# A change to a kernel

A Trainium2 kernel in Tile. Each change is traced through the code before it is run; then its result is given, and at the end why.

## The inputs

From the reference program:

~~~python
D_MODEL = 1024
BATCH = 1
SEQ = 256
DEPTH = 2
MEM_LEN = 256
ROPE_THETA = 500000.0
Q_BLOCK = 128
MLA_HEADS = 8
MLA_NOPE = 64
MLA_ROPE = 32
MLA_V = 64
MLA_Q_LORA = 384
MLA_KV_LORA = 256
DIFF_HEADS = 8
DIFF_D = 64
DIFF_ROT = DIFF_D // 4
MEM_HEADS = 4
MEM_HD = 128
N_BRANCH = 3
D_FF = 4 * D_MODEL
DEEPNORM_ALPHA = (2 * DEPTH) ** 0.25
DEEPNORM_BETA = (8 * DEPTH) ** -0.25
LN_EPS = 1e-5
MLA_OUT = MLA_HEADS * MLA_V
DIFF_QK = DIFF_HEADS * 2 * DIFF_D
DIFF_OUT = DIFF_HEADS * 2 * DIFF_D
MEM_OUT = MEM_HEADS * MEM_HD
BRANCH_W = MLA_OUT + DIFF_OUT + MEM_OUT
IN_SIZES = (MLA_Q_LORA, MLA_KV_LORA, MLA_ROPE, DIFF_QK, DIFF_QK, DIFF_OUT, MEM_OUT, N_BRANCH * D_MODEL)
N_IN = sum(IN_SIZES)
F32 = jnp.float32
PLE_DIM = 256
EPS = 1e-6
NEG = -1e30
TINY = 1e-30
SSD_W = D_MODEL
SSD_HEAD_DIM = 64
SSD_H = SSD_W // SSD_HEAD_DIM
SSD_G = 2
SSD_HG = SSD_H // SSD_G
SSD_N = 128
SSD_CONV = 5
SSD_XBC = SSD_W + 2 * SSD_G * SSD_N
SSD_CHUNK = 64
HG_W = D_MODEL
HG_HEAD_DIM = 128
def setup_inputs(seed=0):
    out = dict(first_inputs(seed))
    for name, value in second_inputs(seed + 1).items():
        if name != "x":
            out[name + "_2"] = value
    return out
def setup_inputs(seed=0):
    import zlib
    import numpy as np
    out = dict(_drawn_inputs(seed))
    spreads = {}
    factors = {'b_gate': 8.0,
     'mla_q_norm': 8.0,
     'mla_kv_norm': 8.0,
     'diff_subln': 5.19,
     'ssd_conv_b_2': 2.705,
     'ssd_d_2': 8.0,
     'ssd_norm_g_2': 4.259,
     'hg_lb_raw_2': 6.239,
     'hg_norm_g_2': 7.315,
     'ml_i_bias_2': 8.0,
     'ml_norm_g_2': 8.0,
     'norm_ffn_g_2': 3.172,
     'ffn_conv_b_2': 3.162,
     'final_norm_g_2': 2.755}
    for name, (base, spread) in spreads.items():
        noise = np.random.default_rng([zlib.crc32(name.encode()), seed]).standard_normal(out[name].shape)
        drawn = base * np.exp(spread * noise) if base else spread * noise
        out[name] = jnp.asarray(drawn.astype(out[name].dtype))
    for name, factor in factors.items():
        out[name] = (out[name] * factor).astype(out[name].dtype)
    return out
~~~

## The kernel

This version passes the check below. Parts that the changes do not touch are left out, as marked.

~~~python
import math
from contextlib import ExitStack
import numpy as np
import concourse.bass as bass
import concourse.tile as tile
from concourse import mybir
F32 = mybir.dt.float32
F32R = mybir.dt.float32r
BF16 = mybir.dt.bfloat16
I32 = mybir.dt.int32
AF = mybir.ActivationFunctionType
ALU = mybir.AluOpType
AX = mybir.AxisListType
PSUM = bass.MemoryType.PSUM
ADD, SUB, MUL, MAX, MIN = ALU.add, ALU.subtract, ALU.mult, ALU.max, ALU.min
P = 128
S = 256
D = 1024
DEPTH = 2
LN_EPS = 1e-5
EPS = 1e-6
TINY = 1e-30
ALPHA = (2 * DEPTH) ** 0.25
THETA = 500000.0
# ... lines 25 to 30 stand in the diff
C_U = 128
C_ONE = 256
C_L = 384
C_INVM = 512
C_INVD = 528
# ... lines 36 to 43 stand in the diff
    c[:, C_ID:C_ID + P] = np.eye(P)
    c[:, C_U:C_U + P] = i[:, None] <= i[None, :]
    c[:, C_ONE:C_ONE + P] = 1.0
    c[:, C_EPS] = EPS
    c[:, C_L:C_L + P] = i[:, None] >= i[None, :]
    c[:, C_INVM:C_INVM + 16] = THETA ** (-np.arange(0, 32, 2) / 32.0)
    c[:, C_INVD:C_INVD + 8] = THETA ** (-np.arange(0, 16, 2) / 16.0)
    c[:, C_HPI] = math.pi / 2
    s, t = i[:, None] % 32, np.arange(32)[None, :]
    c[:, C_MASK:C_MASK + 32] = s == t
# ... lines 54 to 60 stand in the diff
        self.parts, self.per = parts, per
    def __getitem__(self, key):
        p, k, *rest = key
        if isinstance(k, slice):
# ... lines 65 to 67 left out
            k, part = slice(a % n, (b - 1) % n + 1), self.parts[a // n]
        else:
            k, part = k % self.per, self.parts[k // self.per]
        return part[(p, k, *rest)]
class Kern:
    def __init__(self, ctx, tc, a, out, dbg=None):
# ... lines 74 to 76 left out
        self.V, self.A, self.T, self.G = nc.vector, nc.scalar, nc.tensor, nc.gpsimd
        pool = lambda n, b, **k: ctx.enter_context(tc.tile_pool(name=n, bufs=b, **k))
        self.pc = pool("const", 1)
        self.pw = pool("wgt", 2)
        self.pb = pool("big", 1)
        self.pm = pool("mid", 2)
        self.pt = pool("tiny", 4)
# ... lines 84 to 90 stand in the diff
        self.consts()
    def nm(self, n):
        self.nid += 1
        return f"{n}_{self.nid}"
    def slot(self, shape, dt=F32):
        assert int(np.prod(shape)) <= SLOT
        t = self.pb.tile([P, SLOT], dt, tag="s4", name=self.nm("s4"), bufs=self.nslot)
# ... lines 98 to 102 left out
    def tok(self, *shape):
        return Cat([self.slot((1,) + shape) for _ in range(2)], 1)
    def shape(self, t, shape):
        n = int(np.prod(shape))
        v = t[:, :n]
        if len(shape) == 2:
            v = v.rearrange("p (a b) -> p a b", a=shape[0])
# ... lines 110 to 121 stand in the diff
        return self.shape(t, shape)
    def pmm(self, shape):
        return self.psum("mm", shape, 3)
    def ptp(self, shape):
        return self.psum("tp", shape, 3)
    def ppo(self, shape):
        return self.psum("po", shape, 2)
    def dump(self, name, src):
        if name in self.dbg:
            if isinstance(src, tuple):
                for k in (0, 4):
                    self.nc.sync.dma_start(out=self.dbg[name][:, k:k + 4], in_=src[0][:, k:k + 4].bitcast(F32))
            else:
                self.nc.sync.dma_start(out=self.dbg[name], in_=src)
    def consts(self):
        nc, V = self.nc, self.V
        c = self.pc.tile([P, C_N], F32, name="cst")
        with self.tc.high_priority(20 * AHEAD):
            nc.sync.dma_start(out=c[:, :P], in_=self.a["consts"][:, :P])
        nc.sync.dma_start(out=c[:, P:], in_=self.a["consts"][:, P:])
# ... lines 142 to 155 stand in the diff
    def unit(self, parts, kt, n):
        if self.early:
            what, hl = self.early.pop(0)
            assert what == (str(parts), kt, n)
# ... lines 160 to 162 left out
        with self.tc.high_priority(AHEAD):
            for k in range(0, kt, per):
                m = min(per, kt - k)
                raw, h, l = (self.shape(self.pw.tile([P, 1024], dt, tag=tag, name=self.nm(tag), bufs=b), (m, n))
# ... lines 167 to 172 left out
                i.append(self.A.copy(out=h, in_=raw))
                i.append(self.V.tensor_tensor(out=l, in0=raw, in1=h.bitcast(F32), op=SUB))
                hs.append(h)
                ls.append(l)
        h, l = Cat(hs, per), Cat(ls, per)
        if self.fence:
            last = self.fence.pop(0)
            for n, x in enumerate(i):
# ... lines 181 to 183 left out
    def prefetch(self, parts, kt, n):
        with self.tc.high_priority(4 * AHEAD):
            self.early.append(((str(parts), kt, n), self.unit(parts, kt, n)))
    def mm(self, **k):
        return self.T.matmul(**k)
# ... lines 189 to 191 left out
        self.tc.add_manual_dep(ins.ins, after.ins.name, NOSYNC, reason="order")
    def dense_b(self, x, w, evac):
# ... lines 194 to 199 left out
        for c0 in range(0, n, step):
            cw = min(step, n - c0)
            h, l = self.unit(parts or [w[:, c0:c0 + cw]], nk, cw)
            for j in range(0, cw, 256):
# ... lines 204 to 206 left out
                for i in range(m):
                    o = j + i * P
                    for k in range(nk):
                        for q, (wt, xt) in enumerate(((h, xh), (h, xl), (l, xh))):
                            self.mm(out=ps[:tw, i], lhsT=wt[:, k, o:o + tw], rhs=xt[:, k],
                                          start=k == 0 and q == 0, stop=k == nk - 1 and q == 2)
                evac((c0 + j) // P, m, ps)
            yield
    def dense_a(self, x, cols, evac, last=False, first=False, then=None):
        xh, xl = x
        for ci, w in enumerate(cols):
# ... lines 218 to 222 left out
            tail = 2 if (last and ci == len(cols) - 1 or first and ci == 0) and len(starts) > 1 else 1
            groups = [[k0] for k0 in starts[:-tail]] + [starts[-tail:]]
            for group in groups:
                wts = [self.unit([w[k0 * P:min(nk, k0 + ku) * P]], min(ku, nk - k0), width) for k0 in group]
                if then is not None and ci == len(cols) - 1 and group[-1] == starts[-1]:
                    then()
                for tt in range(2):
                    for k0, (h, l) in zip(group, wts):
                        for k in range(k0, min(nk, k0 + ku)):
                            for q, (xt, wt) in enumerate(((xh, h), (xl, h), (xh, l))):
                                self.mm(out=pss[tt], lhsT=xt[:, k, tt * P:(tt + 1) * P], rhs=wt[:, k - k0],
# ... lines 234 to 236 left out
                yield
# ... lines 238 to 243 left out
    def mix(self, main, side, rate, rest=True):
        due, live = 0.0, True
        for _ in main:
            due += rate
            while live and due >= 1:
                due -= 1
                live = next(side, self) is not self
        if rest:
            self.run(side)
    def pipe(self, gens):
# ... lines 254 to 256 left out
        while live or more:
# ... lines 258 to 261 left out
            yield
    def weave(self, *gens):
        live = list(gens)
        while live:
            for g in list(live):
                if next(g, self) is self:
                    live.remove(g)
                else:
                    yield
    def seq(self, *gens):
        for g in gens:
            yield from g
    def split(self, xh, xl, src, scale=None):
        if scale is None:
            return (self.A.copy(out=xh, in_=src),
                    self.V.tensor_tensor(out=xl, in0=src, in1=xh.bitcast(F32), op=SUB))
        else:
            self.A.mul(out=xh, in_=src, mul=scale)
            self.V.scalar_tensor_tensor(out=xl, in0=src, scalar=scale, in1=xh.bitcast(F32), op0=MUL, op1=SUB)
    def copy(self, out, in_):
        self.evn += 1
        if self.evn % 2:
            self.V.tensor_copy(out=out, in_=in_)
        else:
            self.A.copy(out=out, in_=in_)
    def to_ch(self, block, nk, evac, tts=(0, 1), w=P):
        for tt in tts:
            for k0 in range(0, nk, 4):
                n = min(4, nk - k0)
                ps = self.ptp((n, P))
                for k in range(n):
                    self.tr(out=ps[:w, k], in_=block(tt, k0 + k), identity=self.ident)
                evac(tt, k0, n, ps[:w])
    def rsqrt(self, out, x, scale, eps, add=None):
        V = self.V
        n = x.shape[1]
        v, y, t = self.tiny((n,)), self.tiny((n,)), self.tiny((n,))
        V.tensor_scalar(out=v, in0=x, scalar1=-0.5 * scale, scalar2=-0.5 * eps if add is None else add, op0=MUL, op1=ADD)
        i = self.tiny((n,), I32)
        V.tensor_scalar(out=i, in0=v.bitcast(I32), scalar1=0x7FFFFFFF, scalar2=1, op0=ALU.bitwise_and,
                        op1=ALU.arith_shift_right)
        V.tensor_scalar(out=y.bitcast(I32), in0=i, scalar1=-1, scalar2=0x5F3759DF - 0x400000, op0=MUL, op1=ADD)
# ... lines 304 to 308 left out
            else:
                V.tensor_tensor(out=t, in0=y, in1=y, op=MUL)
                V.tensor_tensor(out=t, in0=t, in1=v, op=MUL)
                V.scalar_tensor_tensor(out=o, in0=t, scalar=1.5, in1=y, op0=ADD, op1=MUL)
# ... lines 313 to 319 stand in the diff
            self.nc.sync.dma_start(out=r[o:o + n], in_=v.rearrange("(n p) -> n p", p=P))
            offs.append((o, n))
            o += n
        ps = self.ptp((P,))
        self.tr(out=ps[:, :rows], in_=r[:rows], identity=self.ident[:rows, :rows])
        c = self.pc.tile([P, P], F32, tag="pcol" + tag, name=self.nm("pcol"), bufs=2)
        self.V.tensor_copy(out=c[:, :rows], in_=ps[:, :rows])
        return [c[:, o:o + n] for o, n in offs]
    def row_bc(self, vec):
        t = self.slot((D,))
        self.nc.sync.dma_start(out=t, in_=vec.rearrange("(o n) -> o n", o=1).broadcast_to([P, D]))
        return t
    def rope_tables(self):
        nc, V, A = self.nc, self.V, self.A
        n = 24
        pi = self.tiny((2,), I32)
        nc.sync.dma_start(out=pi, in_=self.a["positions"].rearrange("b (t p) -> p (b t)", p=P), allow_slow_non_contiguous=True)
        pf = self.tiny((2,))
        V.tensor_copy(out=pf, in_=pi)
        ang, k, r = (self.s2((2, n)) for _ in range(3))
        for tt in range(2):
            V.tensor_scalar(out=ang[:, tt], in0=self.c[:, C_INVM:C_INVM + n], scalar1=pf[:, tt:tt + 1], scalar2=None, op0=MUL)
        mg = 1.5 * 2.0 ** 23
        V.tensor_scalar(out=k, in0=ang, scalar1=1.0 / (2 * math.pi), scalar2=mg, op0=MUL, op1=ADD)
        V.tensor_scalar(out=k, in0=k, scalar1=mg, scalar2=None, op0=SUB)
        c1, c2 = 6.28125, 0.0019350051879882812
        c3 = 2 * math.pi - c1 - c2
        for q, cc in enumerate((c1, c2, c3)):
            V.scalar_tensor_tensor(out=r, in0=k, scalar=-cc, in1=ang if q == 0 else r, op0=MUL, op1=ADD)
        lim = 3.1415925
        V.tensor_scalar(out=r, in0=r, scalar1=lim, scalar2=-lim, op0=MIN, op1=MAX)
        sn, cs = self.s2((2, n)), self.s2((2, n))
        A.activation(out=sn, in_=r, func=AF.Sin)
        A.activation(out=r, in_=r, func=AF.Abs)
        A.activation(out=cs, in_=r, func=AF.Sin, scale=-1.0, bias=self.c[:, C_HPI:C_HPI + 1])
        self.rope = {}
        for half, o in ((16, 0), (8, 16)):
            t = self.pc.tile([P, 2, 2, 2, half], F32, name=f"rope{half}")
# ... lines 358 to 361 left out
    def rotate(self, x, tt, half):
        V = self.V
# ... lines 364 to 368 left out
        V.tensor_tensor(out=tf, in0=xr, in1=c.rearrange("p a b -> p (a b)").unsqueeze(1).to_broadcast([P, g, 2 * half]), op=MUL)
        for i in range(2):
            V.tensor_tensor(out=u[:, :, i], in0=x[:, :, (1 - i) * half:(2 - i) * half],
                            in1=s[:, i].unsqueeze(1).to_broadcast([P, g, half]), op=MUL)
        V.tensor_tensor(out=xr, in0=tf, in1=u.rearrange("p g a b -> p g (a b)"), op=ADD)
    def exps(self, sc, scale):
        m = sc.shape[1]
        mx, sm, r = self.tiny((m,)), self.tiny((m,)), self.tiny((m,))
        self.V.reduce_max(out=mx, in_=sc, axis=AX.X)
        self.V.tensor_scalar(out=mx, in0=mx, scalar1=-scale, scalar2=None, op0=MUL)
        e = self.s2((m, S))
        for i in range(m):
            self.A.activation(out=e[:, i], in_=sc[:, i], func=AF.Exp, bias=mx[:, i:i + 1], scale=scale,
                              accum_out=sm[:, i:i + 1])
        self.V.reciprocal(out=r, in_=sm)
        return e, r
    def pt_of(self, e):
        ps = self.ptp((2, S))
        for qt in range(2):
            for kt in range(2):
                self.tr(out=ps[:, kt, qt * P:(qt + 1) * P], in_=e[:, qt, kt * P:(kt + 1) * P], identity=self.ident)
        pT = self.s2((2, S))
        self.copy(pT, ps)
        return pT
    def scores(self, *pairs):
        scs = [self.ptp((2, S)) for _ in pairs]
        for qt in range(2):
            for sc, (q, k) in zip(scs, pairs):
                self.mm(out=sc[:, qt], lhsT=q[:, qt * P:(qt + 1) * P], rhs=k, start=True, stop=True)
        return scs
    def values(self, po, pT, v):
        for qt in range(2):
            for kt in range(2):
                self.mm(out=po[qt], lhsT=pT[:, kt, qt * P:(qt + 1) * P], rhs=v[kt], start=kt == 0, stop=kt == 1)
    def mem_kv(self, l):
# ... lines 404 to 407 left out
        return (self.dense_b(self.memT, w[:, :512], lambda j, m, ps: self.copy(kT[:, j:j + m], ps)),
                self.dense_a(self.memT, self.chunks(w[:, 512:]), lambda ci, tt, ps: self.copy(v[:, tt], ps), first=True))
    def load_ch(self, src, nk=8):
        t = self.tok(nk * P)
        for tt in range(2):
            self.nc.sync.dma_start(out=t[:, tt], in_=src[tt * P:(tt + 1) * P])
# ... lines 414 to 416 left out
    def splitter(self, x, ends=None):
        def evac(tt, k0, n, ps):
            hh, ll = (t[:, k0:k0 + n, tt * P:(tt + 1) * P] for t in x)
            i = self.split(hh, ll, ps)
            if ends is not None:
                ends.append(i)
        return evac
    def affine(self, xT, g, b, ends):
        def evac(tt, k0, n, ps):
            t = self.s2((n, P))
            hh, ll = (q[:, k0:k0 + n, tt * P:(tt + 1) * P] for q in xT)
            for k in range(n):
                c = slice(k0 + k, k0 + k + 1)
# ... lines 430 to 437 left out
        V, A = self.V, self.A
# ... lines 439 to 450 left out
        for tt in range(2):
# ... lines 452 to 455 left out
        V = self.V
        mv, rs = self.tiny((2,)), self.tiny((1,))
        V.bn_aggr(out=mv, in_=st[tt])
# ... lines 459 to 463 left out
    def first_layer(self, l, x, xT, last, filler):
        nc, V, A, T, a = self.nc, self.V, self.A, self.T, self.a
# ... lines 466 to 470 left out
        V.tensor_scalar(out=bg, in0=bg, scalar1=0.5, scalar2=None, op0=MUL)
        V.tensor_scalar(out=sub, in0=sub, scalar1=1.0 - lam0, scalar2=None, op0=MUL)
# ... lines 473 to 478 left out
        A.activation(out=lr, in_=lr, func=AF.Exp)
        nlam = self.pc.tile([P, 1], F32, tag="nlam", name=self.nm("nlam"), bufs=2)
        V.tensor_tensor(out=nlam, in0=lr[:, 1:2], in1=lr[:, 0:1], op=SUB)
        V.tensor_scalar(out=nlam, in0=nlam, scalar1=-lam0, scalar2=None, op0=ADD)
# ... lines 483 to 516 left out
        c0, cols = 640, []
# ... lines 518 to 535 left out
        for tt in range(2):
# ... lines 537 to 545 left out
        def plain(heads, q, k, v, width, scale, out):
            po = [self.ppo((heads, width)) for _ in range(2)]
# ... lines 548 to 560 left out
        def diff():
            po = [None]
# ... lines 563 to 580 left out
        def diff_norm():
            for qt in range(2):
                ms, rd = self.tiny((8,)), self.tiny((8,))
# ... lines 584 to 636 left out
        rows = [self.row_bc(a[n][l]) for n in ("ln1_g", "ln1_b")]
# ... lines 638 to 644 left out
        self.layernorm(r, st, x1, x1T, (g1, b1), rows)
# ... lines 646 to 663 left out
        r2, st = self.tok(D), stats()
# ... lines 665 to 667 left out
        rows = [self.row_bc(a[n][l]) for n in ("ln2_g", "ln2_b")]
        x2 = self.tok(D)
        if last:
            ms = self.s2((2, 2), tag="ms", bufs=2)
            def rest(tt):
                self.last_norm(r2, st, x2, rows, ms, tt)
# ... lines 674 to 676 left out
        self.layernorm(r2, st, x2, x2T, (g2, b2), rows)
        for tt in range(2):
# ... lines 679 to 681 left out
        V = self.V
# ... lines 683 to 690 left out
    def rms_ch(self, h, ms, g, rest=None, split=True):
        V, A = self.V, self.A
        uT = self.pair(8)
        ends = []
        with self.tc.high_priority(3 * AHEAD):
            hn = self.tok(D) if g is not None else h
            evac = self.affine(uT, g, None, ends) if g is not None else self.splitter(uT, ends)
            block = lambda tt, k: hn[:, tt, k * P:(k + 1) * P]
            for tt in range(2):
                if rest is not None:
                    rest(tt)
                if g is not None:
                    c0, rs = self.tiny((1,)), self.tiny((1,))
                    V.tensor_scalar(out=c0, in0=ms[:, tt, 0:1], scalar1=-0.5 / D, scalar2=-0.5 * EPS, op0=MUL, op1=ADD)
                    self.rsqrt(rs, ms[:, tt, 1:2], 1.0 / D, None, c0)
                    for c in (slice(0, 512), slice(512, D)):
# ... lines 707 to 714 left out
        self.A.activation(out=self.s2((512,)), in_=h[:, tt, ci * 512:(ci + 1) * 512], func=AF.Square,
                          accum_out=ms[:, tt, ci:ci + 1])
    def conv(self, y, ps, taps, bias):
        V, A = self.V, self.A
# ... lines 719 to 721 left out
        for i in range(m):
            A.activation(out=y[:, i], in_=ps[:, i], func=AF.Identity, scale=w[i][c], bias=bias(i))
# ... lines 724 to 732 left out
    def silu2(self, out, x, t=None):
        if t is None:
            t = self.s2(x.shape[1:])
        self.A.activation(out=t, in_=x, func=AF.Tanh, scale=0.5)
        self.V.scalar_tensor_tensor(out=out, in0=t, scalar=1.0, in1=x, op0=ADD, op1=MUL)
    def rows(self, src, add=None):
        T = self.T
        ps = self.ptp((S,))
        for d, w, tri, t0 in ((0, self.UW, self.U, 0), (32, self.LW, self.L, 1)):
            o = ps[d:d + 32]
            t1 = 1 - t0
            self.mm(out=o, lhsT=src[:, t0, d:d + 32], rhs=w, start=True, stop=False)
            if add is not None:
                for t in range(2):
                    self.mm(out=o[:, t * P:(t + 1) * P], lhsT=add[:, t, d:d + 32], rhs=self.ident, start=False, stop=False)
            self.mm(out=o[:, t1 * P:(t1 + 1) * P], lhsT=src[:, t1, d:d + 32], rhs=tri, start=False, stop=True)
        r = self.s2((S,), tag="rows", bufs=2)
        self.V.tensor_copy(out=r[:64], in_=ps[:64])
        return r
    def rows_tok(self, r):
# ... lines 753 to 782 stand in the diff
        flat = lambda v: v.rearrange("a b -> (a b)")
        nmix, cw, cbias, sng, hng, mng, nffn = self.params(
            [a["norm_mix_g_2"][l], flat(a["ssd_conv_w_2"][l]), a["ssd_conv_b_2"][l], a["ssd_norm_g_2"][l],
             a["hg_norm_g_2"][l], a["ml_norm_g_2"][l], a["norm_ffn_g_2"][l]], "a")
        fw = a["ffn_conv_w_2"][l]
        cols = [fw[0], fw[1]] + ([flat(a["hg_lb_raw_2"][i]) for i in range(DEPTH)] if l else [])
        f0, f1, *lbr = self.params(cols, "b")
        f2, fb = self.params([fw[2], a["ffn_conv_b_2"][l]], "c")
        sb = self.pc.tile([P, 96], F32, tag="sbias", name=self.nm("sbias"), bufs=2)
        for o, v in ((0, flat(a["ssd_dt_bias_2"][l])), (32, flat(a["ml_f_bias_2"][l])), (48, flat(a["ml_i_bias_2"][l])),
                     (64, flat(a["ssd_a_log_2"][l]))):
            n = v.shape[0]
            nc.sync.dma_start(out=sb[:, o:o + n], in_=v.rearrange("(o n) -> o n", o=1).broadcast_to([P, n]))
        dsk = self.pc.tile([P, 8], F32, tag="dsk", name=self.nm("dsk"), bufs=2)
        dv_ = a["ssd_d_2"][l].rearrange("(k two) -> two k", two=2)
        for i in range(2):
            nc.sync.dma_start(out=dsk[i * 64:(i + 1) * 64], in_=dv_[i:i + 1].broadcast_to([64, 8]), allow_slow_non_contiguous=True)
        V.tensor_scalar(out=dsk, in0=dsk, scalar1=0.5, scalar2=None, op0=MUL)
        for g_, c_ in ((sng, 0.5), (hng, 0.25), (mng, 0.5)):
            V.tensor_scalar(out=g_, in0=g_, scalar1=c_, scalar2=None, op0=MUL)
        if l:
            lb = self.pc.tile([P, 4, 16], F32, tag="lb", name=self.nm("lb"), bufs=2)
            mx, e0, e1 = (self.tiny((16,)) for _ in range(3))
            V.tensor_tensor(out=mx, in0=lbr[0], in1=lbr[1], op=MAX)
            for e_, r_ in ((e0, lbr[0]), (e1, lbr[1])):
                V.tensor_tensor(out=e_, in0=r_, in1=mx, op=SUB)
                A.activation(out=e_, in_=e_, func=AF.Exp)
# ... lines 810 to 814 left out
            V.tensor_tensor(out=lb[:, 0], in0=e1, in1=e0, op=SUB)
# ... lines 816 to 819 left out
    def second_layer(self, l, h, ms, rest):
        nc, V, A, a = self.nc, self.V, self.A, self.a
# ... lines 822 to 824 left out
        bc = lambda v: v.unsqueeze(1).to_broadcast([P, 2, v.shape[1]])
        def hg_cols(hg):
            o = 512 * hg
            q, fr, v = self.slot((4, S)), [self.slot((4, S)) for _ in range(2)], self.slot((2, 512))
            def gen():
                yield from self.dense_a(uT, [w[:, 5664 + o:5664 + o + 512]], lambda ci, tt, ps: A.copy(out=v[:, tt], in_=ps), first=hg == 0)
                for d in range(2):
                    c = 3616 + d * D + o
# ... lines 833 to 838 stand in the diff
        self.run(self.dense_b(uT, [w[:, 10784:10816], w[:, 2560:2592]], lambda j, m, ps: self.copy(smT[:64], ps[:64, 0])))
        ps = self.ptp((2, 64))
        for tt in range(2):
            self.tr(out=ps[:, tt], in_=smT[:64, tt * P:(tt + 1) * P], identity=self.ident[:64, :64])
        sm = self.s2((2, 64), tag="sm", bufs=1)
        V.tensor_copy(out=sm, in_=ps)
        y, t0, t1, t2 = (self.s2((2, 48)) for _ in range(4))
        V.tensor_tensor(out=y[:, :, :32], in0=sm[:, :, 32:], in1=bc(sb[:, :32]), op=ADD)
        V.scalar_tensor_tensor(out=y[:, :, 32:], in0=sm[:, :, 16:32], scalar=-1.0, in1=bc(sb[:, 32:48]), op0=MUL, op1=SUB)
        A.activation(out=t0, in_=y, func=AF.Abs)
        A.activation(out=t0, in_=t0, func=AF.Exp, scale=-1.0)
        V.tensor_scalar(out=t1, in0=t0, scalar1=2.0, scalar2=None, op0=ADD)
        V.reciprocal(out=t1, in_=t1)
        V.tensor_tensor(out=t0, in0=t0, in1=t1, op=MUL)
        V.tensor_tensor(out=t1, in0=t0, in1=t0, op=MUL)
        V.tensor_scalar(out=t2, in0=t1, scalar1=1.0 / 15, scalar2=None, op0=MUL)
        for n in (13, 11, 9, 7, 5, 3):
            V.scalar_tensor_tensor(out=t2, in0=t2, scalar=1.0 / n, in1=t1, op0=ADD, op1=MUL)
        V.scalar_tensor_tensor(out=t2, in0=t2, scalar=1.0, in1=t0, op0=ADD, op1=MUL)
        V.tensor_scalar(out=y, in0=y, scalar1=0.0, scalar2=None, op0=MAX)
        V.scalar_tensor_tensor(out=y, in0=t2, scalar=2.0, in1=y, op0=MUL, op1=ADD)
        dt = self.s2((2, 32), tag="dt", bufs=1)
        V.tensor_copy(out=dt, in_=y[:, :, :32])
        ea = self.tiny((32,))
        A.activation(out=ea, in_=sb[:, 64:96], func=AF.Exp)
        pa, sf, ig = (self.s2((2, 2, 32), tag="pad", bufs=3) for _ in range(3))
        for t in (pa, sf, ig):
            V.memset(t, 0.0)
        for tt in range(2):
            dir2 = lambda v: v.rearrange("p (d n) -> p d n", d=2)
            V.tensor_tensor(out=pa[:, tt, :, :16], in0=dir2(dt[:, tt]), in1=dir2(ea), op=MUL)
# ... lines 870 to 872 left out
        pa, sf, ig = cat(pa), cat(sf), cat(ig)
        xs, bcm = self.chan(8), self.slot((4, S))
        def ev_x(j, m, ps):
            y = self.s2((m, S))
            self.conv(y, ps, lambda i: [cw[:, 12 * t + j + i:12 * t + j + i + 1] for t in range(5)],
                      lambda i: cbias[:, j + i:j + i + 1])
# ... lines 879 to 888 stand in the diff
                for s in range(2):
                    self.mm(out=ps[:, s], lhsT=bcm[:, g, s * P:(s + 1) * P], rhs=bcm[:, 2 + g], start=True, stop=True)
                c = self.slot((2, 384))
                A.mul(out=c[:, :, :S], in_=ps, mul=0.125)
                for s in range(2):
                    A.copy(out=c[:, s, S:], in_=c[:, s, s * P:(s + 1) * P])
                cb.append(c)
            yield
            def inputs(g):
                t = [self.slot((2, 8, 64)) for _ in range(2)]
                xd.append(t)
                for tt in range(2):
                    ps = self.ptp((4, P))
                    for k in range(4):
                        self.tr(out=ps[:, k], in_=xs[:, 4 * g + k, tt * P:(tt + 1) * P], identity=self.ident)
                    for d in range(2):
                        q = dt[:, tt, d * 16 + 8 * g:d * 16 + 8 * (g + 1)].unsqueeze(2).to_broadcast([P, 8, 64])
# ... lines 906 to 914 stand in the diff
                po = self.ppo((S,))
                first, last, every = slice(0, P), slice(P, S), slice(0, S)
# ... lines 917 to 923 stand in the diff
            for hp in range(8):
                if hp % 4 == 0:
                    yield from inputs(hp // 4)
                es = [weights(2 * hp)]
                yield
                if done:
                    outputs(*done.pop())
                es.append(weights(2 * hp + 1))
                yield
                done.append((hp, es))
            outputs(*done.pop())
            yield
# ... lines 936 to 939 left out
        def ssd_norm(out):
            ps = self.ptp((2, S))
            for g in range(2):
                for k in range(4):
                    sq = self.s2((S,))
                    A.activation(out=sq, in_=yT[:, 4 * g + k], func=AF.Square)
                    self.mm(out=ps[:, g], lhsT=self.ones, rhs=sq, start=k == 0, stop=k == 3)
            rb = self.s2((2, S))
            A.activation(out=rb, in_=ps, func=AF.Sqrt, scale=0.25 / 512, bias=self.c[:, C_EPS:C_EPS + 1])
            V.reciprocal(out=rb, in_=rb)
            for g in range(2):
                V.tensor_tensor(out=yT[:, 4 * g:4 * g + 4], in0=yT[:, 4 * g:4 * g + 4],
                                in1=rb[:, g:g + 1].to_broadcast([P, 4, S]), op=MUL)
                for k in range(4 * g, 4 * g + 4):
                    A.activation(out=out[0][:, k], in_=yT[:, k], func=AF.Copy, scale=sng[:, k:k + 1])
                    V.scalar_tensor_tensor(out=out[1][:, k], in0=yT[:, k], scalar=sng[:, k:k + 1],
                                           in1=out[0][:, k].bitcast(F32), op0=MUL, op1=SUB)
        def gate(b, gt):
            return self.dense_b(uT, w[:, 11840 + b * D:11840 + (b + 1) * D],
                                lambda j, m, ps: A.activation(out=gt[:, j:j + m], in_=ps, func=AF.Tanh, scale=0.5))
        def branch(b, gt, x, wb):
            yield from self.dense_b(x, wb, self.merge(merged, gt, b == 0))
        def hg_gate(hg):
            o = 512 * hg
            gg = self.slot((4, S))
            def ev_gg(j, m, ps):
                t = self.s2((m, S))
                self.silu2(t, ps)
                for i in range(m):
                    c = 4 * hg + j + i
                    A.activation(out=gg[:, j + i], in_=t[:, i], func=AF.Copy, scale=hng[:, c:c + 1])
            return gg, self.dense_b(uT, w[:, 6688 + o:6688 + o + 512], ev_gg)
        def ml_cols(hg):
# ... lines 973 to 976 left out
            def gen():
                yield from self.dense_b(uT, w[:, 7712 + o:7712 + o + 512], lambda j, m, ps: self.copy(q[:, j:j + m], ps))
                yield from self.dense_b(uT, w[:, 8736 + o:8736 + o + 512],
                                        lambda j, m, ps: A.mul(out=k[:, j:j + m], in_=ps, mul=128 ** -0.5))
                yield from self.dense_a(uT, [w[:, 9760 + o:9760 + o + 512]],
                                        lambda ci, tt, ps: self.copy(va[:, tt, :, :P], ps.rearrange("p (a b) -> p a b", b=P)))
            return (q, k, va), gen()
        def ml_gate(hg):
            o = 512 * hg
            mo = self.slot((4, S))
            def ev_o(j, m, ps):
                t = self.s2((m, S))
                A.activation(out=t, in_=ps, func=AF.Tanh, scale=0.5)
                for i in range(m):
                    c = 4 * hg + j + i
                    A.activation(out=mo[:, j + i], in_=t[:, i], func=AF.Identity, scale=mng[:, c:c + 1], bias=mng[:, c:c + 1])
            return mo, self.dense_b(uT, w[:, 10816 + o:10816 + o + 512], ev_o)
        def ml_rows():
            ra = self.rows(sf, ig)
            rm = self.s2((S,), tag="rows", bufs=2)
            V.tensor_tensor_scan(out=rm[:32], data0=ra[:32], data1=ra[:32], initial=-3.0e38, op0=MAX, op1=MAX)
            V.tensor_copy(out=rm[32:64], in_=ra[32:64])
            for n in range(8):
# ... lines 1000 to 1013 stand in the diff
                hd = 4 * hg + i
# ... lines 1015 to 1029 stand in the diff
                    den = self.tiny((2,))
                    A.activation(out=den, in_=ps[:, :, 128], func=AF.Abs)
                    V.tensor_tensor(out=den, in0=den, in1=em[:, tt, :, hd], op=MAX)
                    V.reciprocal(out=den, in_=den)
                    o = hs[:, tt, i]
                    A.activation(out=o, in_=ps[:, 0, :P], func=AF.Copy, scale=den[:, 0:1])
                    V.scalar_tensor_tensor(out=o, in0=ps[:, 1, :P], scalar=den[:, 1:2], in1=o, op0=MUL, op1=ADD,
                                           accum_out=sums[:, 0, tt, i:i + 1])
            yield from self.pipe([head(i) for i in range(4)])
            out = out()
            V.tensor_scalar(out=sums[:, 0], in0=sums[:, 0], scalar1=-1.0 / P, scalar2=None, op0=MUL)
            for tt in range(2):
                junk = self.s2((P,))
                for i in range(4):
                    A.activation(out=junk, in_=hs[:, tt, i], func=AF.Square, bias=sums[:, 0, tt, i:i + 1],
                                 accum_out=sums[:, 1, tt, i:i + 1])
                rs = self.tiny((4,))
# ... lines 1047 to 1050 left out
                ps = self.ptp((4, P))
                for i in range(4):
                    self.tr(out=ps[:, i], in_=hs[:, tt, i], identity=self.ident)
                self.gated(out, mo)(tt, 0, 4, ps)
            yield
# ... lines 1056 to 1064 stand in the diff
            def new():
                parts.append(self.pair(4))
                return parts[-1]
            return new
        whole = lambda parts: tuple(Cat([q.parts[0] for q in z], 4) for z in zip(*parts))
        side = mlstm(0, rows, *m0, mo0, half(ym))
        self.mix(self.dense_b(uT, w[:, :1024], ev_z), side, MIX[1], False)
# ... lines 1072 to 1074 left out
        self.mix(self.seq(gate(0, gt), branch(0, gt, ysT, a["w_br_ssd_2"][l])), side, MIX[1])
        h1, h1d = hg_cols(1)
        gg1, gg1d = hg_gate(1)
        self.mix(self.seq(h1d, gg1d), self.hgrn(l, 0, *h0, gg0, half(yh), lb), MIX[2])
# ... lines 1079 to 1081 left out
        self.mix(self.seq(m1d, mo1d, gate(1, gt)), self.hgrn(l, 1, *h1, gg1, half(yh), lb), MIX[3])
        yhT = whole(yh)
        self.dump(f"yh{l}", yhT)
        gt2 = self.chan(8)
        self.mix(self.seq(branch(1, gt, yhT, a["w_br_hg_2"][l]), gate(2, gt2)), mlstm(1, rows, *m1, mo1, half(ym)), MIX[4])
# ... lines 1087 to 1092 stand in the diff
        def add(h, ms):
            def ev(ci, tt, ps):
                o = h[:, tt, ci * 512:(ci + 1) * 512]
                V.tensor_tensor(out=o, in0=o, in1=ps, op=ADD)
# ... lines 1097 to 1099 left out
        pt = self.s2((2, 256))
        for tt in range(2):
            nc.sync.dma_start(out=pt[:, tt], in_=a["p_2"][l, 0, tt * P:(tt + 1) * P])
        pT = self.s2((2, S), F32R), self.s2((2, S), F32R)
        self.to_ch(lambda tt, k: pt[:, tt, k * P:(k + 1) * P], 2, self.splitter(pT))
        ms = self.s2((2, 2), tag="ms", bufs=2)
        self.run(self.dense_a(mT, self.chunks(a["w_out_2"][l]), add(h, ms), True))
        for tt in range(2):
            self.dump(f"mix{l}_{tt}", h[:, tt])
        pp = self.tok(D)
# ... lines 1110 to 1115 left out
        for j in range(0, F, 2):
# ... lines 1117 to 1119 left out
            for o in (0, F):
# ... lines 1121 to 1124 left out
                ys.append(y)
# ... lines 1126 to 1131 left out
        def ev_p(ci, tt, ps):
            t = self.s2((512,))
            c = slice(ci * 512, (ci + 1) * 512)
            A.activation(out=t, in_=ps, func=AF.Tanh, scale=0.5)
# ... lines 1136 to 1138 left out
        ms = self.s2((2, 2), tag="ms", bufs=2)
        self.run(self.dense_a(hT, self.chunks(a["w_ple_gate_2"][l]), ev_p, True, True,
                              then=(lambda: self.first_unit(l + 1)) if l < DEPTH - 1 else None))
        for tt in range(2):
# ... lines 1143 to 1152 left out
    def hgrn(self, l, hg, q, f, v, gg, yT, lb):
        V, A, T = self.V, self.A, self.T
        k, Q = [self.slot((4, S)) for _ in range(2)], [self.slot((4, S)), q]
        for d in range(2):
            A.activation(out=k[d], in_=f[d], func=AF.Sigmoid, scale=-1.0)
        for d in range(2):
            A.activation(out=f[d], in_=f[d], func=AF.Tanh, scale=0.5)
# ... lines 1160 to 1170 left out
        yield
# ... lines 1172 to 1177 left out
        def prod(o, lh, rh):
            self.mm(out=o, lhsT=lh, rhs=rh, start=True, stop=True)
        mask = lambda m: m.unsqueeze(1).to_broadcast([P, 8, 32])
        flat = lambda t: t.rearrange("p a b c -> p (a b) c")
        ps = self.ptp((4, 2, 32))
        blocks(ps, lambda o, i, c, b: prod(o, ks[i // 2][:, i % 2, c:c + 32], q[:, i, c:c + 32]), 32)
        V.tensor_tensor(out=flat(ac), in0=flat(ps), in1=mask(self.masks[0]), op=MUL)
        for d in range(2):
            V.tensor_tensor(out=Q[d], in0=q, in1=f[d], op=MUL)
        yield
        tp = f
        for n in range(8):
            L = 1 << n
            if L <= 16:
                ps = self.ptp((4, 2, 32))
                def small(o, i, c, b):
                    o = o.rearrange("p (n two l) -> p n two l", two=2, l=L)
                    for d in range(2):
                        qb = Q[d][:, i, c:c + 32].rearrange("p (n two l) -> p n two l", two=2, l=L)
# ... lines 1197 to 1199 left out
                if L == 16:
# ... lines 1201 to 1240 left out
        for tt in range(2):
            po = self.ppo((4, P))
# ... lines 1243 to 1258 left out
        V = self.V
        g = self.row_bc(self.a["final_norm_g_2"])
        for tt in range(2):
# ... lines 1262 to 1283 left out
        for tt in range(2):
# ... lines 1285 to 1291 left out
        for tt in range(2):
# ... lines 1293 to 1323 left out
~~~

## The check

Each version is built for the chip and then run in the instruction-level simulator with its race detector on. The run must end, and the outputs must be finite and agree with the reference within bounds. A version can fail by a data race, a semaphore race, a deadlock, NaN or inf, wrong values, a read of memory that it has not written, or a refusal by the build. The simulator fills memory that was never written with NaN and refuses most reads of bytes that still belong to an earlier tile. Tile gives a tile its slot at its first write; tiles of one tag take their slots in the order in which the code first writes them, while other ready work may be reordered; a deadlock over slots is found when the kernel is built.

## Change 1, to the kernel above

~~~diff
--- before.py
+++ after.py
@@ -25,6 +25,7 @@
 BIG = 1e30
 SLOT = 1040
 AHEAD = 100
+DEC = 4
 MIX = (1.5, 0.5, 1.1, 1.2, 1.3)
 NOSYNC = mybir.DependencyInfo(mybir.DependencyClass.NoSync, mybir.DependencyReason.DATA)
 C_ID = 0
@@ -36,8 +37,7 @@
 C_HPI = 536
 C_EPS = 537
 C_MASK = 538
-C_E = C_MASK + 6 * 32
-C_N = C_E + 64
+C_N = C_MASK + 6 * 32
 def const_array():
     c = np.zeros((P, C_N), np.float32)
     i = np.arange(P)
@@ -54,7 +54,6 @@
     for n, w in enumerate((1, 2, 4, 8, 16)):
         m = (s // (2 * w) == t // (2 * w)) & (s // w != t // w)
         c[:, C_MASK + 32 * (n + 1):C_MASK + 32 * (n + 2)] = m
-    c[:, C_E:C_E + 64] = (i[:, None] % 64) == np.arange(64)[None, :]
     return c
 class Cat:
     def __init__(self, parts, per):
@@ -84,7 +83,9 @@
         self.nslot = 24
         self.fence = []
         self.early = []
+        self.spare, self.turn = True, 0
         self.par = {}
+        self.pd = pool("rowd", 1, space=bass.MemoryType.DRAM)
         self.ps = pool("ps", 4, space=PSUM)
         self.evn = 0
         self.nid = 0
@@ -110,12 +111,16 @@
         elif len(shape) == 3:
             v = v.rearrange("p (a b c) -> p a b c", a=shape[0], b=shape[1])
         return v
-    def s2(self, shape, dt=F32, bufs=10, tag="s2"):
+    def s2(self, shape, dt=F32, bufs=7, tag="s2"):
+        if tag == "s2" and self.spare:
+            self.turn += 1
+            if self.turn * DEC // 12 != (self.turn - 1) * DEC // 12:
+                return self.shape(self.pm.tile([P, 768], dt, tag="dec", name=self.nm(tag), bufs=DEC), shape)
         n = 512 if tag == "s2" else int(np.prod(shape))
         t = self.pm.tile([P, n], dt, tag=tag, name=self.nm(tag), bufs=bufs)
         return self.shape(t, shape)
     def tiny(self, shape, dt=F32):
-        t = self.pt.tile([P, 32], dt, tag="tiny", name=self.nm("tiny"), bufs=40)
+        t = self.pt.tile([P, 32], dt, tag="tiny", name=self.nm("tiny"), bufs=32)
         return self.shape(t, shape)
     def psum(self, tag, shape, bufs):
         t = self.ps.tile([P, 512], F32, tag=tag, name=self.nm(tag), bufs=bufs)
@@ -142,14 +147,9 @@
         self.c = c
         self.ident = c[:, C_ID:C_ID + P]
         self.U, self.L = c[:, C_U:C_U + P], c[:, C_L:C_L + P]
-        self.E = self.pc.tile([P, 64], F32R, name="E")
-        V.tensor_copy(out=self.E, in_=c[:, C_E:C_E + 64])
-        self.identb = self.pc.tile([P, P], BF16, name="identb")
-        V.tensor_copy(out=self.identb, in_=self.ident)
-        self.inv_u = self.pc.tile([P, P], BF16, name="inv_u")
-        V.tensor_scalar(out=self.inv_u, in0=self.U, scalar1=-BIG, scalar2=BIG, op0=MUL, op1=ADD)
-        self.inv_l = self.pc.tile([P, P], BF16, name="inv_l")
-        V.tensor_scalar(out=self.inv_l, in0=self.L, scalar1=-BIG, scalar2=BIG, op0=MUL, op1=ADD)
+        self.bar = self.pc.tile([P, 3, P], BF16, name="bar")
+        for n, tri in enumerate((self.U, self.L, self.U)):
+            self.G.tensor_scalar(out=self.bar[:, n], in0=tri, scalar1=-BIG, scalar2=BIG, op0=MUL, op1=ADD)
         self.ones = c[:, C_ONE:C_ONE + P]
         self.UW, self.LW = c[:, C_U:C_U + S], c[:, C_ONE:C_ONE + S]
         self.masks = [c[:, C_MASK + 32 * n:C_MASK + 32 * (n + 1)] for n in range(6)]
@@ -313,7 +313,7 @@
     def params(self, vecs, tag):
         rows = sum(int(np.prod(v.shape)) // P for v in vecs)
         assert rows <= P
-        r = self.pc.tile([P, P], F32, tag="prow", name=self.nm("prow"), bufs=2)
+        r = self.pc.tile([P, P], F32, tag="prow", name=self.nm("prow"), bufs=1)
         o, offs = 0, []
         for v in vecs:
             n = int(np.prod(v.shape)) // P
@@ -753,30 +753,26 @@
         ps = self.ptp((2, 64))
         for tt in range(2):
             self.tr(out=ps[:, tt], in_=r[:64, tt * P:(tt + 1) * P], identity=self.ident[:64, :64])
-        t = self.s2((2, 64), tag="rtok", bufs=3)
+        t = self.s2((2, 64), tag="rtok", bufs=4)
         self.V.tensor_copy(out=t, in_=ps)
         return t
-    def rows_hl(self, r):
-        R = self.s2((S,), F32R, tag="R", bufs=1)
-        self.A.copy(out=R[:64], in_=r[:64])
-        self.V.tensor_tensor(out=R[64:], in0=r[:64], in1=R[:64].bitcast(F32), op=SUB)
-        return R
-    def decay(self, R, h, tok):
-        out = []
-        for s in range(2):
-            ps = self.ptp((384,))
-            full, part = ((h, self.inv_u), (32 + h, self.inv_l))
-            if s:
-                full, part = part, full
-            cols = slice(s * P, (s + 1) * P)
-            for o, (r, inv), tok_cols, diag in ((ps[:, :S], full, slice(0, S), cols), (ps[:, S:], part, cols, slice(0, P))):
-                self.mm(out=o, lhsT=self.E[:, r:r + 1].to_broadcast([P, P]), rhs=R[:, tok_cols], start=True, stop=False)
-                self.mm(out=o[:, diag], lhsT=self.identb, rhs=inv, start=False, stop=True)
-            e = self.s2((384,))
-            for o, r in ((slice(0, S), full[0]), (slice(S, 384), part[0])):
-                self.A.activation(out=e[:, o], in_=ps[:, o], func=AF.Exp, scale=-1.0, bias=tok[:, s, r:r + 1])
-            out.append(e)
-        return out
+    def rows_out(self, r, heads, tag):
+        d = self.pd.tile([heads, 2, 384], F32, tag=tag, name=self.nm(tag), bufs=2)
+        f, b = r[:heads], r[32:32 + heads]
+        for s, c, src in ((0, slice(0, S), f), (0, slice(S, 384), b[:, :P]), (1, slice(0, S), b), (1, slice(S, 384), f[:, P:])):
+            self.nc.gpsimd.dma_start(out=d[:, s, c], in_=src)
+        return d
+    def decay(self, rd, h, tok):
+        e = self.s2((2, 384), tag="dec", bufs=DEC)
+        with self.tc.high_priority(AHEAD):
+            self.nc.gpsimd.dma_start(out=e, in_=rd[h:h + 1].broadcast_to([P, 2, 384]))
+            b = e.rearrange("p s (n t) -> p s n t", t=P)
+            self.G.tensor_tensor(out=b[:, 0, 0:3:2], in0=b[:, 0, 0:3:2], in1=self.bar[:, 0:2], op=ADD)
+            self.G.tensor_tensor(out=b[:, 1, 1:3], in0=b[:, 1, 1:3], in1=self.bar[:, 1:3], op=ADD)
+        for s, r in ((0, (h, 32 + h)), (1, (32 + h, h))):
+            for o, q in ((slice(0, S), r[0]), (slice(S, 384), r[1])):
+                self.A.activation(out=e[:, s, o], in_=e[:, s, o], func=AF.Exp, scale=-1.0, bias=tok[:, s, q:q + 1])
+        return e
     def second_params(self, l):
         nc, V, A, a = self.nc, self.V, self.A, self.a
         lb = None
@@ -833,6 +829,7 @@
                     yield from self.dense_b(uT, w[:, c:c + 512], lambda j, m, ps: A.copy(out=fr[d][:, j:j + m], in_=ps))
                 yield from self.dense_b(uT, w[:, 2592 + o:2592 + o + 512], lambda j, m, ps: self.silu2(q[:, j:j + m], ps))
             return (q, fr, v), gen()
+        self.spare = False
         h0, h0d = hg_cols(0)
         next(h0d)
         smT = self.s2((S,), tag="rows", bufs=2)
@@ -879,10 +876,12 @@
             self.silu2(xs[:, j:j + m] if j < 8 else bcm[:, j - 8:j - 8 + m], y)
         xbc = self.dense_b(uT, w[:, 1024:2560], ev_x)
         yT = xs
+        def ssd_rows():
+            r = self.rows(pa)
+            srows.extend((self.rows_tok(r), self.rows_out(r, 16, "rds")))
+            yield
         def ssd():
-            r = self.rows(pa)
-            tok = self.rows_tok(r)
-            R = self.rows_hl(r)
+            tok, rd = srows
             cb, xd = [], []
             for g in range(2):
                 ps = self.ptp((2, S))
@@ -906,9 +905,8 @@
                         V.tensor_tensor(out=t[d][:, tt], in0=ps.rearrange("p n (a b) -> p (n a) b", b=64), in1=q, op=MUL)
                 yield
             def weights(hd):
-                e = self.decay(R, hd, tok)
-                for s in range(2):
-                    V.tensor_tensor(out=e[s], in0=e[s], in1=cb[hd // 8][:, s], op=MUL)
+                e = self.decay(rd, hd, tok)
+                V.tensor_tensor(out=e, in0=e, in1=cb[hd // 8], op=MUL)
                 return e
             def outputs(hp, es):
                 xf, xb = xd[hp // 4]
@@ -917,7 +915,7 @@
                 for n, (x, s, o, e) in enumerate(((xf, 0, every, every), (xb, 0, first, slice(S, 384)),
                                                   (xf, 1, last, slice(S, 384)), (xb, 1, every, every))):
                     for i in range(2):
-                        self.mm(out=po[64 * i:64 * i + 64, o], lhsT=x[:, s, 2 * hp % 8 + i], rhs=es[i][s][:, e],
+                        self.mm(out=po[64 * i:64 * i + 64, o], lhsT=x[:, s, 2 * hp % 8 + i], rhs=es[i][:, s, e],
                                 start=n == 0, stop=n == 3)
                 V.scalar_tensor_tensor(out=yT[:, hp], in0=xs[:, hp], scalar=dsk[:, hp:hp + 1], in1=po, op0=MUL, op1=ADD)
             done = []
@@ -1000,14 +998,15 @@
                 d = 1 << n
                 V.tensor_tensor(out=rm[32:64, :S - d], in0=rm[32:64, :S - d], in1=rm[32:64, d:], op=MAX)
             atok, mtok = self.rows_tok(ra), self.rows_tok(rm)
-            R = self.rows_hl(rm)
-            em = self.s2((2, 64), tag="rtok", bufs=3)
+            rd = self.rows_out(rm, 8, "rdm")
+            em = self.s2((2, 64), tag="rtok", bufs=4)
             V.tensor_tensor(out=em, in0=atok, in1=ig, op=SUB)
             V.tensor_tensor(out=em, in0=em, in1=mtok, op=SUB)
             A.activation(out=em, in_=em, func=AF.Exp)
-            return R, atok, em.rearrange("p t (d n) -> p t d n", d=2)
+            rows.extend((rd, atok, em.rearrange("p t (d n) -> p t d n", d=2)))
+            yield
         def mlstm(hg, rows, q, k, va, mo, out):
-            R, atok, em = rows
+            rd, atok, em = rows
             hs = self.slot((2, 4, P))
             sums = self.s2((2, 2, 4), tag="sums", bufs=2)
             def head(i):
@@ -1015,15 +1014,15 @@
                 sp = self.ptp((2, S))
                 for s in range(2):
                     self.mm(out=sp[:, s], lhsT=k[:, i, s * P:(s + 1) * P], rhs=q[:, i], start=True, stop=True)
-                e = self.decay(R, hd, atok)
+                e = self.decay(rd, hd, atok)
+                V.tensor_tensor(out=e[:, :, :S], in0=e[:, :, :S], in1=sp, op=MUL)
                 for s in range(2):
-                    V.tensor_tensor(out=e[s][:, :S], in0=e[s][:, :S], in1=sp[:, s], op=MUL)
-                    V.tensor_tensor(out=e[s][:, S:], in0=e[s][:, S:], in1=sp[:, s, s * P:(s + 1) * P], op=MUL)
+                    V.tensor_tensor(out=e[:, s, S:], in0=e[:, s, S:], in1=sp[:, s, s * P:(s + 1) * P], op=MUL)
                 yield
                 for tt in range(2):
                     ps = self.ppo((2, 129))
-                    f = [(e[0][:, tt * P:(tt + 1) * P], 0)] + ([(e[1][:, S:], 1)] if tt else [])
-                    b = [(e[1][:, tt * P:(tt + 1) * P], 1)] + ([] if tt else [(e[0][:, S:], 0)])
+                    f = [(e[:, 0, tt * P:(tt + 1) * P], 0)] + ([(e[:, 1, S:], 1)] if tt else [])
+                    b = [(e[:, 1, tt * P:(tt + 1) * P], 1)] + ([] if tt else [(e[:, 0, S:], 0)])
                     for d, ops in enumerate((f, b)):
                         for n, (lh, s) in enumerate(ops):
                             self.mm(out=ps[:, d], lhsT=lh, rhs=va[:, s, i, :129], start=n == 0, stop=n == len(ops) - 1)
@@ -1056,9 +1055,9 @@
         m0, m0d = ml_cols(0)
         gg0, gg0d = hg_gate(0)
         mo0, mo0d = ml_gate(0)
-        self.mix(xbc, h0d, 1, False)
-        self.mix(self.seq(h0d, m0d, mo0d, gg0d), ssd(), MIX[0])
-        rows = ml_rows()
+        srows, rows = [], []
+        self.mix(xbc, self.seq(ssd_rows(), h0d), 1, False)
+        self.mix(self.seq(h0d, ml_rows(), m0d, mo0d, gg0d), ssd(), MIX[0])
         ysT = self.pair(8)
         ym, yh = [], []
         def half(parts):
@@ -1087,6 +1086,7 @@
         ymT = whole(ym)
         self.dump(f"ym{l}", ymT)
         self.run(branch(2, gt2, ymT, a["w_br_ml_2"][l]))
+        self.spare = True
         mT = self.pair(8)
         for k in range(0, 8, 2):
             self.split(mT[0][:, k:k + 2], mT[1][:, k:k + 2], merged[:, k:k + 2], 0.5)
~~~

### Trace

1. The diff, hunk by hunk.
- `DEC = 4` is added. The 64 `C_E` columns leave `const_array`.
- `Kern.__init__` gains `spare`, `turn` and a DRAM pool `rowd`.
- `s2`: tag "s2" goes from 10 to 7 buffers of 2048 B. While `spare` is true, some s2 tiles come from tag "dec", 4 × 3072 B. `tiny` goes from 40 to 32.
- `consts`: `E`, `identb`, `inv_u` and `inv_l` go; `bar` [P, 3, P] BF16 is written by GpSimd.
- `params`: "prow" goes from 2 buffers to 1.
- "rtok" goes from 3 to 4. `rows_hl` becomes `rows_out`, four DMAs into a DRAM tile [heads, 2, 384]. `decay` becomes a broadcast DMA, two GpSimd adds and four Exps, with no PSUM.
- `second_layer`: `spare` is False from before `h0` until after the last branch.
- `ssd` takes `srows`; `weights`, `outputs` and `head` index one tile `e[:, s, ...]`.
- `ml_rows` becomes a generator filling `rows`.
- The mixes become `mix(xbc, seq(ssd_rows(), h0d), 1, False)` and `mix(seq(h0d, ml_rows(), m0d, mo0d, gg0d), ssd(), MIX[0])`.

2. Space. The printed tags change by −256 (C_E), −256 (E), 0 (three BF16 tiles against `bar`, 768 B each), −6144, −1024, −512, +12288, −1024 (R), +512 (rtok), net +3584 B. The weight and constant pools are partly left out, so no total can be formed, and no verdict rests on it.

3. `decay` values. Are the masks on the right blocks? For s = 0 the old code put `inv_u` on cols 0:128 of the full row and `inv_l` on cols 256:384. The new one adds `bar[:, 0:2]` = (U, L) to blocks 0:3:2 = 0 and 2. For s = 1 the old code had `inv_l` on 128:256 and `inv_u` on 256:384; the new one adds `bar[:, 1:3]` = (L, U) to blocks 1 and 2. They match.

4. `rows_out` sources. (0, 256:384) gets `b[:, :P]`, and (1, 256:384) gets `f[:, P:]`. These are the old `part` rows with `cols` = s·P. Heads are 16 for ssd (rows 0–15, 32–47) and 8 for mLSTM (0–7, 32–39), and `rd[h:h + 1]` stays in range with h up to 15 and 7. The Exp bias columns h and 32 + h agree with these rows.

5. Legality. The GpSimd adds touch SBUF only; the DMAs touch SBUF and DRAM only. The Pool reads after Pool or DMA writes go through tiles, for which Tile places the waits. `e[:, :, :S]` times `sp` has a single PSUM input. Shapes [P, 2, 384] for `e` and `cb` agree.

6. "dec" slots. Could ssd hold more than 4? At hp = 1: done holds 2, `weights(2)` makes 3, `outputs(*done.pop())` is issued and then `weights(3)` is made, so 4 at most before any release. `spare` is False there, so no s2 tile takes one. For "rtok": ssd's `tok`, then `atok`, `mtok` and `em` come to 4. That fits.

7. When are `srows` and `rows` filled? `ssd()` and `mlstm(0, rows, ...)` are generators whose bodies start at their first `next`. `mix` gives the side one `next` per yield of `xbc`, so `ssd_rows` runs at the first. `rows` is filled by the second mix's main, which `for _ in main` runs to its end. Both unpackings see full lists.

8. How far does `h0d` get in the first mix? Let `xbc` yield N times over 1536 columns. With rate 1 the side gets N steps: step 1 is spent by `ssd_rows()`, leaving N − 1 for `h0d`. `h0d` is a `dense_a` over 512 columns, at least one yield, of which `next(h0d)` took one. Then come three `dense_b` calls of 512 columns each: fr[0], fr[1], q, again 1536 columns. Line 194–199 with `step` is left out; at step 256, N = 6 and those three give 6 yields, at step 512 both are 3. A larger step gives `xbc` fewer yields than the three calls. So at least N yields are left, against N − 1 taken. `h0d` is unfinished when the mix ends, at least in the last chunk of q.

9. What happens to the unfinished generator? In the old code `self.mix(xbc, h0d, 1, False)` passed the named object, which stayed suspended and resumed in the next mix. Now the side is the unnamed `self.seq(ssd_rows(), h0d)`, suspended inside `yield from g` with g = `h0d`. With `rest` False, `mix` returns without draining it, and its last reference goes. Python then closes the `seq` generator: GeneratorExit is raised at its `yield from`, and a `yield from` hands a close on to its inner generator. So `h0d` is closed too, and its own inner `dense_b`.

10. Does anything keep it alive? The name `h0d` keeps the object but not its state: a closed generator gives StopIteration at once. In `self.seq(h0d, ml_rows(), m0d, ...)` the first `yield from g` thus returns immediately, with no Python error, and `ml_rows()` follows. The remaining matmuls and `silu2(q[:, j:j + m], ps)` evacuations are never issued.

11. Size of the hole at step 256, if `dense_a` had 3 groups (its `ku` is left out): 5 steps go to 2 of `dense_a` and 3 of `dense_b`, so fr[0] and half of fr[1] are written; the other half of fr[1] and all of q are not. With any step at least the last chunk of q is missing.

12. Who reads it? `self.hgrn(l, 0, *h0, gg0, half(yh), lb)` runs `A.activation(out=k[d], in_=f[d], ...)` over full f[d], then `prod(o, ks[...], q[:, i, c:c + 32])` for all four i, and `V.tensor_tensor(out=Q[d], in0=q, in1=f[d], op=MUL)`. No other printed line writes q of `h0` before. These slots in "s4" hold NaN or an earlier tile's data, so the read is of bytes this tile never wrote.

13. The other mixes. `side` of mLSTM 0 is a name passed directly, so its two-part use survives. The remaining `seq` objects are mains run to their end or sides with `rest` true.

14. Weighing. The closed `h0d` is certain on every schedule and follows from Python alone. Its first effect is a read of the unwritten part of q or fr[1] in `hgrn` of head group 0. A builder that rejects a read of a tile with no first write would show it as a refusal, less likely; NaN downstream comes later. The forecast is a read of memory never written.

Verdict before the run: it reads memory that it has not written, or goes out of bounds (chance of passing: 4 in 100).

### Result

The version read memory that it had not written, or went out of bounds.

~~~text
RuntimeError: Attempt to read data for sbuf tensor s4_2050_11153 (id: 1708) accessed memory that's potentially conflicting with
  - s4_1767_9396 (line 98, 
~~~

## Trying a fix

Steps 8 to 12 found it: the unnamed `seq` closes `h0d`. The message's read is of s4_2050_11153, likely a never-filled `q` or `f[1]`, whose bytes still belong to s4_1767_9396; its line 98, the `pb.tile` call in `slot`, belongs to that earlier tile, where the text is cut.

~~~diff
--- before.py
+++ after.py
@@ -1057,6 +1057,7 @@
         mo0, mo0d = ml_gate(0)
         srows, rows = [], []
-        self.mix(xbc, self.seq(ssd_rows(), h0d), 1, False)
-        self.mix(self.seq(h0d, ml_rows(), m0d, mo0d, gg0d), ssd(), MIX[0])
+        side = self.seq(ssd_rows(), h0d)
+        self.mix(xbc, side, 1, False)
+        self.mix(self.seq(side, ml_rows(), m0d, mo0d, gg0d), ssd(), MIX[0])
         ysT = self.pair(8)
         ym, yh = [], []
~~~

The name `side` keeps the `seq` suspended inside `h0d`, and the second mix resumes it, so every chunk of f[1] and q is evacuated before `hgrn` reads them. `side` is rebound only after that mix has drained it. No buffer count changes. The remaining risk is a fault hidden so far: "dec", "rtok", "s2" or "tiny" slots that deadlock, or a race around the DRAM rows. The slot counts for "dec" and "rtok" fit by recount. Chance of passing: 82 in 100.

The patched version passed the check.

The pass confirms that the closed generator was the only fault the check met; the patched version was not run on a chip. The patch cures it: the same instructions are issued, now completely, with no order added and nothing of the change given up. Naming `q` or `f[1]` rested on the left-out step; at step 512 `f[0]` could be unfilled too. Passing `ssd_rows()` through its own earlier loop would also have kept `h0d` whole.

## Why change 1 failed

The rule comes from Python's generators and the printed code, not from a skill page: a suspended generator lives only while something refers to it, and closing a wrapper closes what it delegates to. Before the change the name `h0d` referred directly to the generator passed to `mix`, so it stayed suspended. A chip would be harmed too, because the instructions are absent from the program and `hgrn` would compute on stale bytes (not run).

The trace in hindsight. The forecast before the change's run was right. Steps 8 to 10 decided it: N side steps, one spent on `ssd_rows()`, N − 1 for `h0d`, at least N left, then the close through `yield from`. Step 14's naming of `fr[1]` or `q` carries over step 11's assumed step of 256: at step 512 with 3 groups, both of `h0d`'s remaining steps would go to `dense_a`, and `fr[0]` would be unwritten too. Step 8 rested on the left-out `step` line but covered it by comparing equal widths of 1536 columns; step 11 assumed both step 256 and 3 groups in `dense_a`. The result settles step 14's doubt between a refusal by the build and a read: it was a read that met another tile's bytes. The patched version keeps the new `decay`, `rows_out` and "dec" code, so its pass agrees with steps 3 to 6, in the simulator only.

To carry over. When a change wraps a Python generator that is to be resumed later in another generator, such as `seq`, and hands the wrapper to a consumer that may stop early, check who still holds the wrapper: if its last reference goes while it is suspended inside the inner generator, that generator is closed too, and a later `yield from` of it issues nothing and raises no error.
